# A change to a kernel

A Trainium2 kernel in Tile for eight cores. Each change is traced through the code before it is run; then its result is given, and at the end why.

## The inputs

From the reference program:

~~~python
D_MODEL = 1024
BATCH = 1
SEQ = 1024
DEPTH = 2
MEM_LEN = 256
BRANCH_WIDTH = D_MODEL // 2
N_BRANCH = 3
DA_QK_DIM = 64
DA_V_DIM = 2 * DA_QK_DIM
DA_WIDTH = BRANCH_WIDTH
DA_HEADS = DA_WIDTH // DA_V_DIM
DA_QK_WIDTH = 2 * DA_HEADS * DA_QK_DIM
RW_HEAD = 64
RW_WIDTH = BRANCH_WIDTH
RW_HEADS = RW_WIDTH // RW_HEAD
RW_DECAY_LORA = 64
RW_AAA_LORA = 64
RW_SHIFT_WIDTH = 3 * RW_WIDTH + RW_DECAY_LORA + RW_AAA_LORA
MU_SPLITS = (RW_WIDTH, 2 * RW_WIDTH, 3 * RW_WIDTH, 3 * RW_WIDTH + RW_DECAY_LORA)
CA_HEADS = 4
CA_WIDTH = BRANCH_WIDTH
CA_HEAD_DIM = CA_WIDTH // CA_HEADS
ROPE_THETA = 500000.0
ROPE_FRAC = 4
Q_BLOCK = 128
NORM_EPS = 1e-6
GN_EPS = 64e-5
IN_SIZES = (
    DA_QK_WIDTH, DA_QK_WIDTH, DA_WIDTH, DA_WIDTH,
    RW_WIDTH, RW_WIDTH, RW_WIDTH, RW_DECAY_LORA, RW_AAA_LORA,
    RW_WIDTH,
    CA_WIDTH, CA_WIDTH,
    N_BRANCH * D_MODEL,
)
IN_WIDTH = sum(IN_SIZES)
IN_SPLITS = tuple(sum(IN_SIZES[:i + 1]) for i in range(len(IN_SIZES) - 1))
def setup_float32(seed: int = 0) -> dict:
    key = jax.random.key(0)
    ks = jax.random.split(key, 24)
    L = DEPTH
    n = lambda k, shape, s: s * jax.random.normal(k, shape, jnp.float32)
    return {
        'x': n(ks[0], (BATCH, SEQ, D_MODEL), 1.0),
        'mem': n(ks[1], (BATCH, MEM_LEN, D_MODEL), 1.0),
        'norm_g': 1.0 + n(ks[2], (L, D_MODEL), 0.05),
        'mem_norm_g': 1.0 + n(ks[3], (L, D_MODEL), 0.05),
        'w_in': n(ks[4], (L, D_MODEL, IN_WIDTH), D_MODEL ** -0.5),
        'w_mem_kv': n(ks[5], (L, D_MODEL, 2 * CA_WIDTH), D_MODEL ** -0.5),
        'da_q_norm': 1.0 + n(ks[6], (L, DA_QK_DIM), 0.05),
        'da_k_norm': 1.0 + n(ks[7], (L, DA_QK_DIM), 0.05),
        'da_lambda': n(ks[8], (L, 4, DA_QK_DIM), 0.1),
        'da_subln': 1.0 + n(ks[9], (L, DA_V_DIM), 0.05),
        'rw_mu': jax.random.uniform(ks[10], (L, RW_SHIFT_WIDTH), jnp.float32),
        'rw_w0': -3.0 + n(ks[11], (L, RW_WIDTH), 1.0),
        'rw_w_up': n(ks[12], (L, RW_DECAY_LORA, RW_WIDTH), 0.1),
        'rw_a0': n(ks[13], (L, RW_WIDTH), 0.1),
        'rw_a_up': n(ks[14], (L, RW_AAA_LORA, RW_WIDTH), RW_AAA_LORA ** -0.5),
        'rw_k_k': 0.85 + n(ks[15], (L, RW_WIDTH), 0.05),
        'rw_k_a': 1.0 + n(ks[16], (L, RW_WIDTH), 0.05),
        'rw_r_k': n(ks[17], (L, RW_HEADS, RW_HEAD), 0.1),
        'rw_ln_g': 1.0 + n(ks[18], (L, RW_WIDTH), 0.05),
        'rw_ln_b': n(ks[19], (L, RW_WIDTH), 0.02),
        'ca_q_norm': 1.0 + n(ks[20], (L, CA_HEAD_DIM), 0.05),
        'ca_k_norm': 1.0 + n(ks[21], (L, CA_HEAD_DIM), 0.05),
        'w_branch': n(ks[22], (L, N_BRANCH, BRANCH_WIDTH, D_MODEL), BRANCH_WIDTH ** -0.5),
        'w_out': n(ks[23], (L, D_MODEL, D_MODEL), D_MODEL ** -0.5),
    }
def setup_float32(seed=0):
    import zlib
    import numpy as np
    out = dict(_drawn_inputs(seed))
    spreads = {}
    factors = {'mem_norm_g': 8.0,
     'da_q_norm': 3.146,
     'da_k_norm': 3.028,
     'da_lambda': 3.619,
     'da_subln': 3.262,
     'rw_a0': 3.156,
     'rw_k_k': 3.698,
     'rw_ln_b': 6.058,
     'ca_q_norm': 8.0,
     'ca_k_norm': 8.0}
    for name, (base, spread) in spreads.items():
        noise = np.random.default_rng([zlib.crc32(name.encode()), seed]).standard_normal(out[name].shape)
        drawn = base * np.exp(spread * noise) if base else spread * noise
        out[name] = __import__('jax').numpy.asarray(drawn.astype(out[name].dtype))
    for name, factor in factors.items():
        out[name] = (out[name] * factor).astype(out[name].dtype)
    return out
def setup_inputs():
    return {k: jnp.asarray(v).astype(jnp.bfloat16) for k, v in setup_float32(0).items()}
~~~

## The kernel

This version passes the check below. Parts that the changes do not touch are left out, as marked.

~~~python
import contextlib
import math
import ml_dtypes
import numpy as np
from concourse import bass, mybir
from concourse.libnrt import PhysicalAddress, get_dma_mask_from_physical, logical_to_physical_core_id
BF = mybir.dt.bfloat16
F16 = mybir.dt.float16
F32 = mybir.dt.float32
I32 = mybir.dt.int32
F32R = mybir.dt.float32r
AF = mybir.ActivationFunctionType
OP = mybir.AluOpType
AX = mybir.AxisListType
PSUM = bass.MemoryType.PSUM
DBG = [None]
ALL = ("core_a", "core_b", "hbm")
GROUPS = [list(range(8))]
NT = 8
NCH = 5
PSB = (2, 2, 2, 1, 1)
C = 64
LDC = -0.5 * math.exp(-0.5)
EPS = 1e-6
GN_EPS = 64e-5
# ... lines 26 to 42 left out
    def put(name, a):
        nonlocal off
        a = np.asarray(a, np.float32)
        assert a.shape[0] == 128
        cols[name] = (off, a.shape[1])
        parts.append(a)
        off += a.shape[1]
# ... lines 50 to 85 left out
LOCAL = (
# ... lines 87 to 89 left out
class Planner:
    LAT = {"PE": 0.2, "Activation": 0.1, "DVE": 0.13, "Pool": 0.15, "SP": 0.1}
    CHAIN = ("PE", "Activation", "DVE", "Pool")
    TICK, ENTRY = 3.413, 3060.0
    PACE, BULK, DEFER, CAP, HOLD = 1.0, 200, (), 0, ("local_lane",)
    def __init__(self, nc, tc):
        self.nc, self.tc = nc, tc
        self.slots = {}
        self.marks = []
    def pool(self, p, bufs):
        planner = self
        class Pool:
            def tile(self, shape, dt, name=None, tag=None, **kw):
                if tag is not None:
                    kw["tag"] = tag
                t = p.tile(shape, dt, name=name, **kw)
                planner.slots[t[:].tensor.name] = ((id(p), tag or name), kw.get("bufs", bufs))
                return t
        return Pool()
    def mark(self, name, l):
        self.marks.append((len(self.nc.cur_bb.bb.instructions), (name, l)))
# ... lines 111 to 130 left out
    def _cost(self, kind, eng, outs, ins):
        c, cols = self._base(kind, eng, outs, ins)
        if eng in ("DVE", "Activation") and outs:
            c += 0.063 * sum(1 for x in ins if x[5] == 1 and outs[0][5] > 1)
        return c, cols
# ... lines 136 to 155 left out
    def shape(self, ops, level):
        return level
    def run(self, psum, first, start=None):
        nc, tc = self.nc, self.tc
        self.psum = psum
        L = [i for i in nc.cur_bb.bb.instructions][first:]
        ops = []
        hist = {}
        manual = self.manual
        remote = None
        lastw = {}
# ... lines 167 to 169 left out
        for pos, i in enumerate(L, first):
# ... lines 171 to 204 left out
            if kind.startswith("InstRemote"):
                if remote is not None:
                    deps.setdefault(remote, False)
                remote = k
            if i.name in manual:
                deps[byname[manual[i.name]]] = True
            byname[i.name] = k
            cost, cols = (0.05, 0) if eng == "SP" or kind.startswith("InstRemote") or "DMA" in kind else self._cost(kind, eng, outs, ins)
# ... lines 213 to 229 left out
        def lag(a, b):
            if a["size"]:
                return a["size"] + 1.6
            if a["eng"] == b["eng"] and a["eng"] == "PE":
                return 0.0
            return self.LAT[a["eng"]]
# ... lines 236 to 395 left out
        for e in self.CHAIN:
            ks = order.get(e, [])
            for a, b in zip(ks, ks[1:]):
                tc.add_manual_dep(
# ... lines 400 to 404 left out
def i_out_names(i):
    return [a.bass_ap.tensor.name for a in i.outs if getattr(a, "bass_ap", None) is not None]
def kernel(tc, ins, outs):
    nc = tc.nc
    V, S, G, T = nc.vector, nc.scalar, nc.gpsimd, nc.tensor
# ... lines 410 to 416 left out
    w_in = ins["w_in"]
    plan = Planner(nc, tc)
    plan.manual, plan.last = {}, {}
    SYNC = mybir.DependencyInfo(mybir.DependencyClass.Sync, mybir.DependencyReason.DATA)
    def after(ins, name):
        tc.add_manual_dep(ins.ins, name, SYNC, reason="after the gather")
        plan.manual[ins.ins.name] = name
    with contextlib.ExitStack() as es:
        def sbuf(name, bufs):
            return plan.pool(es.enter_context(tc.sbuf_pool(name=name, bufs=bufs)), bufs)
        def psum(name, bufs):
            p = plan.pool(es.enter_context(tc.tile_pool(name=name, bufs=bufs, space=PSUM)), bufs)
            def make(dt=F32):
                t = p.tile([128, 512 if dt == F32 else 1024], dt, name=name)
                psums.add(t[:].tensor.name)
                return t
            return make
        psums = set()
        one = sbuf("one", 1)
        par = sbuf("par", 2)
        wk = sbuf("wk", 1)
# ... lines 438 to 445 left out
        ET = mybir.EngineType
# ... lines 447 to 449 left out
        cst = one.tile([128, cst_np.shape[1]], BF, name="cst")
        rope = one.tile([128, 2, NT, 8], F32, name="rope")
        x0 = one.tile([128, 1024], BF, name="x0")
        ld(out=x0[:], in_=ins["x"][0])
        lda(out=cst[:], in_=cst_d[:, :])
        def cc(name):
            o, n = cols[name]
            return cst[:, o : o + n]
        ident = cc("ident")
        ident32 = one.tile([128, 128], F32, name="ident32")
        cnt = one.tile([128, 4], F32, name="cnt")
        ident16 = one.tile([128, 128], F16, name="ident16")
        def bc8(ap2d, n=NT):
            return ap2d.unsqueeze(1).to_broadcast([ap2d.shape[0], n, ap2d.shape[1]])
        def bcl(ap2d, m):
            return ap2d.unsqueeze(2).to_broadcast([ap2d.shape[0], ap2d.shape[1], m])
        def fl(t):
            return t[:].rearrange("p a b -> p (a b)")
        def rsqrt(v, n, scale, eps, tag):
            h = sm.tile([128, n], F32, name="rs_h" + tag)
            y = sm.tile([128, n], F32, name="rs_y" + tag)
            t = sm.tile([128, n], F32, name="rs_t" + tag)
# ... lines 472 to 484 left out
        def load_params(l, ld, pid):
            q = {}
            def b(name, ap, n):
                t = par.tile([128, n], BF, name="p_" + name)
                ld(out=t[:], in_=ap.partition_broadcast(128))
                q[name] = t
            mu = par.tile([128, 2], BF, name="p_mu")
# ... lines 492 to 497 left out
            up = par.tile([128, 64], BF, name="p_up")
# ... lines 499 to 501 left out
            b0 = par.tile([128, 64], BF, name="p_b0")
# ... lines 503 to 510 left out
            qk = par.tile([128, 128], BF, name="p_qkg")
# ... lines 512 to 515 left out
            lam = par.tile([128, 4, 64], BF, name="p_lam")
# ... lines 517 to 519 left out
        def load_ng(l):
            t = par.tile([128, 1024], BF, name="p_ng")
            ld(out=t[:], in_=ins["norm_g"][l].partition_broadcast(128))
            return t
        def cs(dst, l, c0, n):
            ld(out=dst, in_=w_in[l, :, c0 if isinstance(c0, slice) else bass.ds(c0, n)].rearrange("(k p) c -> p k c", p=128))
        def load_rw_w(l):
            rw = one.tile([128, 8, 256], BF, name="w_rw")
            cs(rw[:, :, 0:128], l, slice(3584, 3712), 128)
            for i in range(2):
                cs(rw[:, :, 128 + i * 64 : 192 + i * 64], l, pid * 64 + (2048 + 512 * i), 64)
            return rw
        def load_da_w(l):
            da = one.tile([128, 8, 128], BF, name="w_da")
            cs(da[:, :, 0:64], l, pid * 64, 64)
            cs(da[:, :, 64:128], l, pid * 64 + 512, 64)
            return da
        order = []
        zoff = dict(zb=3712, za=1536, q=4224, zc=4736, va=1024, vb=3072)
        def w_chunk(l, n):
            if n in zoff:
                order.append(((l, n), w_in[l, :, zoff[n] : zoff[n] + 512], BF))
            elif n == "c" and l == 0:
                for i in range(2):
                    order.append(((l, "b", 2, i), ins["w_branch"][l, 2, 256 * i : 256 * i + 256], F32R))
            elif n in ("c", "a", "b"):
                order.append(((l, "b", "abc".index(n), 0), ins["w_branch"][l, "abc".index(n)], BF))
            else:
                order.append(((l, "g", n), w_in[l, :, 5248 + 512 * n : 5760 + 512 * n], BF))
# ... lines 549 to 561 left out
        def prefetch(upto):
            while len(loaded) < min(upto, len(order)):
                key, src, dt = order[len(loaded)]
                t = wch.tile([128, 4096 if dt == BF else 2048], dt, name="wch")
                i = (ld if dt == BF else G.dma_start)(
                    out=t[:].rearrange("p (k c) -> p k c", k=src.shape[0] // 128), in_=src.rearrange("(k p) c -> p k c", p=128)
                )
                if gate[0] is not None:
                    after(i, gate[0])
                    gate[0] = None
                loaded[key] = t
        hold = [0]
        def used(key):
            hold[0] = max(hold[0], keys.index(key) + 1 + NCH)
            prefetch(hold[0])
        def norm_and_send(x_ap, ng, l, w):
            junk = wk.tile([128, 1024], BF, name="junk", tag="dsq")
            ssq = sm.tile([128, 2], F32, name="ssq")
            for j in range(2):
                js = slice(j * 512, j * 512 + 512)
                S.activation(junk[:, js], x_ap[:, js], AF.Square, accum_out=ssq[:, j : j + 1])
            s1 = sm.tile([128, 1], F32, name="ssq1")
            V.tensor_tensor(s1[:], ssq[:, 0:1], ssq[:, 1:2], OP.add)
            rn = rsqrt(s1[:], 1, 1.0 / 1024, EPS, "1")
            h = wk.tile([128, 1024], F16, name="h", tag="cP")
            hl = one.tile([128, 8, 128], F16, name="hl")
            for j in range(2):
                js = slice(j * 512, j * 512 + 512)
                V.scalar_tensor_tensor(h[:, js], x_ap[:, js], rn[:, 0:1], ng[:, js], OP.mult, OP.mult)
                pt = ps_p(F16)
                for k in range(4):
                    T.transpose(pt[:, k * 128 : k * 128 + 128], h[:, j * 512 + k * 128 : j * 512 + k * 128 + 128], ident16[:])
                e = S.activation(hl[:, 4 * j : 4 * j + 4, :].rearrange("p a b -> p (a b)"), pt[:, 0:512], AF.Copy)
            hT = one.tile([128, 8, 1032], F16, name="hT")
            V.memset(hT[:, :, 7:8], 0.0)
            view = hT[:, :, 8:1032].rearrange("p k (r t) -> p k r t", r=8)
            with tc.collective(replica_groups=GROUPS, shared_outs=[view], sems=1) as co:
                (recv,) = co.sems
                co.remote_dma_broadcast_einops(view, hl[:], remote_sem=recv, repeat="R p k t -> S p k R t")
                co.wait_inc(recv, 16, acquire=[view])
            gate[0] = e.ins.name
            pl = ps_p()
            for k in range(8):
                T.matmul(pl[:, 0:128], w[:, k, 0:128], hl[:, k, :], start=k == 0, stop=k == 7)
            lol = one.tile([128, 128], F16, name="lol")
            S.activation(lol[:], pl[:, 0:128], AF.Copy)
            lo = one.tile([128, 1032], F16, name="lo")
            V.memset(lo[:, 7:8], 0.0)
            view = lo[:, 8:1032].rearrange("p (r t) -> p r t", r=8)
            with tc.collective(replica_groups=GROUPS, shared_outs=[view], sems=1) as co:
                (recv,) = co.sems
                co.remote_dma_broadcast_einops(view, lol[:], remote_sem=recv, repeat="R p t -> S p R t")
                co.wait_inc(recv, 16, acquire=[view])
            def low_part():
                h32 = wk.tile([128, 1024], F32, name="h32", tag="tg")
                hlo = wk.tile([128, 1024], F16, name="hlo", tag="cPT")
                V.scalar_tensor_tensor(h32[:], x_ap, rn[:, 0:1], ng[:], OP.mult, OP.mult)
                G.tensor_tensor(hlo[:], h32[:], h[:], OP.subtract)
                ll = one.tile([128, 8, 128], F16, name="ll")
                pt = ps_p(F16)
                for k in range(8):
                    T.transpose(pt[:, k * 128 : k * 128 + 128], hlo[:, k * 128 : k * 128 + 128], ident16[:])
                S.activation(fl(ll), pt[:], AF.Copy)
                return ll
            return (hT, lo), hl, low_part
        mem = {}
        def mem_load(gname):
            lg = (pid // 4)
            hd = (pid % 4)
            memt = wk.tile([128, 2, 1024], BF, name="memt", tag="xf")
            i = ld(out=memt[:], in_=ins["mem"][0].rearrange("(a p) d -> p a d", p=128))
            after(i, gname)
            g = wk.tile([128, 1024], BF, name="memg", tag="yT")
            ld(out=g[:], in_=ins["mem_norm_g"][bass.ds(lg, 1)][0].partition_broadcast(128))
            wkv = wk.tile([128, 8, 256], BF, name="wkv", tag="brA")
# ... lines 637 to 641 left out
            gq = wk.tile([128, 2, 128], BF, name="memgq")
# ... lines 643 to 645 left out
        def mem_lane():
            memt, g, wkv, gq = (mem[n] for n in ("memt", "g", "wkv", "gq"))
            ssq = sm.tile([128, 2], F32, name="mssq")
            mT = wk.tile([128, 8, 256], F16, name="mT", tag="brB")
            junk = wk.tile([128, 1024], BF, name="junk", tag="yc")
# ... lines 651 to 653 left out
            for a in range(2):
                h = wk.tile([128, 1024], F16, name="mh", tag=("cP", "cPT")[a])
                V.scalar_tensor_tensor(h[:], memt[:, a, :], rn[:, a : a + 1], g[:], OP.mult, OP.mult)
                pt = ps_p(F16)
                for j in range(8):
                    T.transpose(pt[:, j * 128 : j * 128 + 128], h[:, j * 128 : j * 128 + 128], ident16[:])
                S.activation(mT[:, :, a * 128 : a * 128 + 128], pt[:].rearrange("p (a b) -> p a b", a=8), AF.Copy)
            pk = ps_p()
            for a in range(2):
                for k in range(8):
                    T.matmul(pk[:, a * 256 : a * 256 + 256], mT[:, k, a * 128 : a * 128 + 128], wkv[:, k, :], start=k == 0, stop=k == 7)
            yield
            kv = wk.tile([128, 2, 256], F32, name="kv", tag="cqT")
            S.activation(kv[:].rearrange("p a b -> p (a b)"), pk[:], AF.Copy)
            ks = sm.tile([128, 2], F32, name="mks")
# ... lines 669 to 671 left out
            gg = wk.tile([128, 128], F32, name="gg")
            V.tensor_tensor(gg[:], gq[:, 0, :], gq[:, 1, :], OP.mult)
            kn = wk.tile([128, 2, 128], F32, name="kn", tag="cP")
            for a in range(2):
                V.scalar_tensor_tensor(kn[:, a, :], kv[:, a, 0:128], rk[:, a : a + 1], gg[:], OP.mult, OP.mult)
            snd = wk.tile([128, 512], F32R, name="memsnd", tag="yT")
# ... lines 678 to 683 left out
            allm = one.tile([128, 8, 512], F32R, name="allm")
            with tc.collective(replica_groups=GROUPS, shared_outs=[allm[:]], sems=1) as co:
                (recv,) = co.sems
                co.remote_dma_broadcast_einops(allm[:], snd[:], remote_sem=recv, repeat="R p f -> S p R f")
                co.wait_inc(recv, 16, acquire=[allm[:]])
            yield 0.3, 12.0
            flags["allm"] = allm
        flags = {}
        def rw_main(l, q, w, hT, res):
            hT, lo = hT
            f = fl
            mu32 = sm.tile([128, 2], F32, name="mu32")
            V.tensor_copy(mu32[:], q["mu"][:])
            om = sm.tile([128, 2], F32, name="om32")
            V.tensor_scalar(om[:], mu32[:], -1.0, 1.0, OP.mult, OP.add)
            lm = wk.tile([128, 1024], F16, name="lm", tag="pSa")
            V.tensor_scalar(lm[:], lo[:, 7:1031], mu32[:, 0:1], None, OP.mult)
            loT = wk.tile([128, 1024], BF, name="loT")
            V.scalar_tensor_tensor(loT[:], lo[:, 8:1032], om[:, 0:1], lm[:], OP.mult, OP.add)
            S.activation(loT[0:64, :], loT[0:64, :], AF.Tanh)
            pS = wk.tile([128, 1026], F32, name="pS", tag="pSb")
            V.memset(pS[:, 0:1], 0.0)
            rkT = wk.tile([128, 1024], BF, name="rkT")
            for hf in range(2):
                pw = ps_r()
                for k in range(8):
                    T.matmul(pw[:], w[:, k, 128:256], hT[:, k, 8 + 512 * hf : 520 + 512 * hf], start=k == 0, stop=k == 7)
                S.activation(pS[:, 1 + 512 * hf : 513 + 512 * hf], pw[:], AF.Copy, scale=mu32[:, 1:2])
                V.scalar_tensor_tensor(rkT[:, 512 * hf : 512 * hf + 512], pw[:], om[:, 1:2], pS[:, 512 * hf : 512 * hf + 512], OP.mult, OP.add)
                yield
            th = []
            for j in range(2):
# ... lines 716 to 726 left out
                t = wk.tile([128, NT, 64], F16 if j == 0 else BF, name="th%d" % j)
# ... lines 728 to 731 left out
            E = {}
# ... lines 733 to 736 left out
            rk = wk.tile([128, NT, 128], BF, name="rk")
# ... lines 738 to 742 left out
            for j, (n, pp, sc) in enumerate((("E1", pci, LDC), ("Ei", pci, -LDC), ("E0", pce, LDC))):
                E[n] = wk.tile([128, NT, 64], BF, name=n)
                S.activation(f(E[n]), pp[:], AF.Exp, scale=sc, bias=cnt[:, j : j + 1])
            yield 0.55, 0
            kk = wk.tile([128, NT, 64], BF, name="kk")
            kka = wk.tile([128, NT, 64], BF, name="kka", tag="RkT")
            k1 = wk.tile([128, NT, 64], BF, name="k1", tag="bon")
            G.tensor_tensor(kka[:], k, bc8(q["ka"][:]), OP.mult)
            G.tensor_tensor(k1[:], k, kka[:], OP.subtract)
            tmp = wk.tile([128, NT, 64], BF, name="tmp")
            V.tensor_tensor(kk[:], k, bc8(q["kk"][:]), OP.mult)
            V.tensor_tensor(tmp[:], kk[:], kk[:], OP.mult)
            s8 = sm.tile([128, NT], F32, name="s8")
# ... lines 756 to 758 left out
            cat = wk.tile([128, 4, NT, 64], BF, name="cat", tag="pSa")
            at, rt, bt, kt = (cat[:, j] for j in range(4))
            am = wk.tile([128, NT, 64], BF, name="am")
# ... lines 762 to 769 left out
            fch = wk.tile([128, NT], F32, name="fch")
# ... lines 771 to 773 left out
            ab = wk.tile([128, NT, 64], BF, name="ab", tag="k2")
            V.tensor_tensor(ab[:], am[:], kk[:], OP.mult)
            V.tensor_tensor(bt, ab[:], E["Ei"][:], OP.mult)
            xT = wk.tile([128, 4, 4, 128], BF, name="xT", tag="pSb")
            def tr2(js):
                pt = ps_r(BF)
                for d, j in enumerate(js):
                    for m in range(4):
                        T.transpose(
# ... lines 783 to 786 left out
                p4 = pt[:].rearrange("p (m d t) -> p m d t", m=4, d=2)
                if js == (0, 2):
                    V.tensor_copy(xT[:, :, 0, :], p4[:, :, 0, :])
                    S.activation(xT[:, :, 2, :], p4[:, :, 1, :], AF.Copy)
# ... lines 791 to 795 left out
            k2 = wk.tile([128, NT, 64], BF, name="k2", tag="k2b")
# ... lines 797 to 801 left out
            def chT(j, i, h):
                p = (i % 2) * 64
                return xT[p : p + 64, i // 2, j, h * 64 : h * 64 + 64]
            def chT2(i, h):
                p = (i % 2) * 64
                return xT[p : p + 64, i // 2, 0:2, h * 64 : h * 64 + 64]
            def amat(jl, jr, mname, name, tag=None):
                t = wk.tile([128, NT, 64], BF, name=name, tag=tag or name)
# ... lines 810 to 821 left out
            def amat2(jl, names):
                ts = [wk.tile([128, NT, 64], BF, name=n, tag=g) for n, g in names]
# ... lines 824 to 837 left out
            def v3(p):
                return p[:].rearrange("p (a b) -> p a b", a=NT)
            def masked(p, mname, name, tag=None):
                t = wk.tile([128, NT, 64], BF, name=name, tag=tag or name)
                V.tensor_tensor(t[:], v3(p), bc8(cc(mname)), OP.mult)
                return t
            LT = amat(2, 0, "m_su", "LT")
            D = amat(0, 2, "lv1", "D0")
            yield 1.1, 0
            DT = wk.tile([128, NT, 64], BF, name="DT0")
# ... lines 848 to 852 left out
            def plus(p, m):
                T.matmul(p[:], ident, m, start=True, stop=False, skip_group_check=True)
            def per_chunk(fn):
                for i in range(NT):
                    for h in range(2):
                        fn(i, slice(h * 64, h * 64 + 64), slice(i * 64, i * 64 + 64))
            v = res["v"]
            Z = wk.tile([128, NT, 128], BF, name="Z", tag="loT")
# ... lines 861 to 863 left out
            for s in (2, 4, 8, 16, 32):
                px = ps_r()
                per_chunk(lambda i, hs, fs: T.matmul(px[hs, fs], LT[hs, i, :], D[hs, i, :], start=True, stop=True))
                X = masked(px, "lv%d" % s, "X", "E1")
# ... lines 868 to 881 left out
                if s != 32:
# ... lines 883 to 885 left out
                    D2 = wk.tile([128, NT, 64], BF, name="D%d" % s, tag=("kk", "am")[s.bit_length() % 2])
                    V.tensor_copy(f(D2), pd[:])
                    D = D2
# ... lines 889 to 891 left out
                DT2 = wk.tile([128, NT, 64], BF, name="DT%d" % s, tag=("tmp", "th1")[s.bit_length() % 2])
# ... lines 893 to 896 left out
                DT = DT2
                yield (1.1, 0.3) if s != 32 else (0.55, 0.9)
            WU = wk.tile([128, NT, 128], BF, name="WU", tag="rkT")
# ... lines 900 to 911 left out
            PT = wk.tile([128, NT, 64], BF, name="PT", tag="Ei")
# ... lines 913 to 925 left out
            M = wk.tile([128, NT, 64], BF, name="M")
# ... lines 927 to 929 left out
            RW = wk.tile([128, NT, 64], BF, name="RW", tag="E0")
            def side():
                prw = ps_r()
                def rwm(i, hs, fs):
                    T.matmul(prw[hs, fs], WU[hs, i, 0:64], RbT[hs, i, :], start=True, stop=False)
                    T.matmul(prw[hs, fs], rt[hs, i, :], cc("id64")[hs], start=False, stop=True)
                def some(fn, i0):
                    for i in range(i0, i0 + 2):
                        for h in range(2):
                            fn(i, slice(h * 64, h * 64 + 64), slice(i * 64, i * 64 + 64))
# ... lines 940 to 944 left out
            tmp2 = wk.tile([128, NT, 64], BF, name="tmp2", tag="AkT")
            bon = wk.tile([128, NT, 64], BF, name="bon")
            G.tensor_tensor(tmp2[:], r, k2[:], OP.mult)
            G.tensor_tensor(tmp2[:], tmp2[:], bc8(q["rk"][:]), OP.mult)
            y = wk.tile([128, NT, 64], F32, name="y", tag="vT")
            ysq = wk.tile([128, NT, 64], BF, name="ysq", tag="D0")
            yb = wk.tile([128, NT, 64], BF, name="yb", tag="DT0")
            snd = wk.tile([128, NT, 64], BF, name="rwsnd", tag="LT")
            def gnorm(h0):
# ... lines 954 to 967 left out
                mean = sm.tile([128, 4], F32, name="mean")
# ... lines 969 to 975 left out
                var = sm.tile([128, 4], F32, name="var")
# ... lines 977 to 985 left out
            for c in range(1, 2 * NT - 1):
# ... lines 987 to 993 left out
                if c == 5:
                    bs = sm.tile([128, NT], F32, name="bs")
# ... lines 996 to 1010 left out
            rec = one.tile([128, NT, 64], BF, name="rwrec")
            with tc.collective(replica_groups=GROUPS, shared_outs=[rec[:]], sems=1) as co:
                (recv,) = co.sems
                co.remote_dma_broadcast_einops(rec[:], snd[:], remote_sem=recv, rearrange="R p S f -> S p R f")
                co.wait_inc(recv, 16, acquire=[rec[:]])
            res["rw"] = rec
            yield 0.5, 10.0
        def da_lane(l, q, wd, hT, res):
            hp = l == 0
            QD = F16 if hp else BF
            hT = hT[0]
            qk = wk.tile([128, NT, 2, 64], F32 if hp else BF, name="qk")
            vv = res["vv"]
            for i4 in range(2):
                pw = ps_d()
                for d in range(4):
                    i = 4 * i4 + d
                    for k in range(8):
                        T.matmul(pw[:, d * 128 : d * 128 + 128], hT[:, k, 8 + 128 * i : 136 + 128 * i], wd[:, k, :], start=k == 0, stop=k == 7)
                S.activation(qk[:, 4 * i4 : 4 * i4 + 4].rearrange("p a b c -> p (a b c)"), pw[:], AF.Copy)
            res["proj_done"] = True
            flags["dalo"] = True
            sq = wk.tile([128, 2 * NT, 64], BF, name="dsq")
            S.activation(sq[:].rearrange("p a b -> p (a b)"), qk[:].rearrange("p a b c -> p (a b c)"), AF.Square)
            ss = sm.tile([128, 2 * NT], F32, name="dss")
# ... lines 1036 to 1039 left out
            if hp:
                qn = wk.tile([128, NT, 2, 64], F16, name="qn")
# ... lines 1042 to 1044 left out
            if not hp:
                rq = sm.tile([128, NT], F32, name="drq")
                V.tensor_scalar(rq[:], rn2[:, :, 0], 0.125, None, OP.mult)
                V.tensor_tensor(qk[:, :, 1], qk[:, :, 1], bcl(rn2[:, :, 1], 64), OP.mult)
            rt = [wk.tile([128, NT, 8], F32, name="rope%d" % j) for j in range(4)]
# ... lines 1050 to 1060 left out
            qkT = wk.tile([64, 2, 1024], QD, name="qkT")
# ... lines 1062 to 1070 left out
            snd = wk.tile([128, NT, 128], BF, name="dasnd", tag="dsq")
            st = {}
            def score(i):
                n = (i + 1) * 128
                pss = []
                mx = sm.tile([128, 2], F32, name="dmx")
# ... lines 1077 to 1089 left out
                nb = sm.tile([128, 1], F32, name="dnb")
# ... lines 1091 to 1094 left out
                P = wk.tile([128, 1024], BF, name="dP", bufs=2)
                sums = sm.tile([128, 2], F32, name="dsum")
                for b, (ps_, w) in enumerate(pss):
                    S.activation(P[:, b * 512 : b * 512 + w], ps_[:, 0:w], AF.Exp, bias=nb[:], scale=0.125 if hp else rq[:, i : i + 1], accum_out=sums[:, b : b + 1])
                rs = sm.tile([128, 1], F32, name="drs", bufs=4)
# ... lines 1100 to 1104 left out
            def trans(i):
                n = (i + 1) * 128
                P = st[i][0]
# ... lines 1108 to 1110 left out
                PT = wk.tile([128, 1024], BF, name="dPT", bufs=2)
# ... lines 1112 to 1117 left out
            def pv(i):
                P, rs, PT = st.pop(i)
                po = ps_p()
                for j in range(i + 1):
                    T.matmul(po[:, 0:128], PT[:, j * 128 : j * 128 + 128], vv[:, j, 0:128], start=j == 0, stop=j == i)
                S.activation(snd[:, i, :], po[:, 0:128], AF.Copy, scale=rs[:])
                return 0.07 * (i + 1)
# ... lines 1125 to 1140 left out
            rec = one.tile([128, NT, 128], BF, name="darec")
            with tc.collective(replica_groups=GROUPS, shared_outs=[rec[:]], sems=1) as co:
                (recv,) = co.sems
                co.remote_dma_broadcast_einops(rec[:], snd[:], remote_sem=recv, rearrange="R p S f -> S p R f")
                co.wait_inc(recv, 16, acquire=[rec[:]])
            res["da"] = rec
            yield 0.3, 6.0
            res["da_here"] = True
        def chunk_w(key):
            prefetch(keys.index(key) + 1)
            return loaded[key]
        def v_lane(l, q, hl, res):
            snd = one.tile([128, 8, 192], F16, name="vsnd")
# ... lines 1154 to 1166 left out
            rec = one.tile([128, NT, 192], F16, name="vrec")
            with tc.collective(replica_groups=GROUPS, shared_outs=[rec[:]], sems=1) as co:
                (recv,) = co.sems
                co.remote_dma_broadcast_einops(rec[:], snd[:], remote_sem=recv, rearrange="R p S f -> S p R f")
                co.wait_inc(recv, 16, acquire=[rec[:]])
            res["vv"] = rec
            raw = rec[:, :, 128:192]
            om = sm.tile([128, 64], F32, name="omv")
            G.tensor_scalar(om[:], q["muv"][:], -1.0, 1.0, OP.mult, OP.add)
            vm = wk.tile([128, NT, 64], F16, name="vm", tag="tz")
            vo = wk.tile([128, NT, 64], F16, name="vo", tag="vT")
            V.tensor_tensor(vm[:], raw, bc8(q["muv"][:]), OP.mult)
            G.tensor_tensor(vo[:], raw, bc8(om[:]), OP.mult)
            pw = ps_g()
            T.matmul(pw[:], ident, fl(vo), start=True, stop=False, skip_group_check=True)
            T.matmul(pw[:], cc("shift"), fl(vm), start=False, stop=False, skip_group_check=True)
            T.matmul(pw[:, 64:512], cc("last"), fl(vm)[:, 0:448], start=False, stop=True, skip_group_check=True)
            v = res["v"] = wk.tile([128, NT, 64], BF, name="v")
            S.activation(fl(v), pw[:], AF.Copy)
            yield
        def local_lane(l, q, hl, ll, res):
            z = res["z"] = {}
            res["nl"] = lam_phase(l, q)
            tg = res["tg"] = wk.tile([128, 3072], BF, name="tg")
            for n in LOCAL[l]:
                if n == "c":
                    yield from attend_lane(l, q, res)
                    continue
                if n not in zoff:
                    w = chunk_w((l, "g", n))
                    pw = ps_g()
                    for k in range(8):
                        T.matmul(pw[:], hl[:, k, :], w[:, k * 512 : k * 512 + 512], start=k == 0, stop=k == 7)
                    used((l, "g", n))
                    S.activation(tg[:, n * 512 : n * 512 + 512], pw[:], AF.Tanh, scale=0.5)
                    continue
                w = chunk_w((l, n))
                hs = (hl, ll) if n == "q" and l == 0 else (hl,)
                pw = ps_g()
                for m, h in enumerate(hs):
                    for k in range(8):
                        T.matmul(pw[:], h[:, k, :], w[:, k * 512 : k * 512 + 512], start=k == 0 and m == 0, stop=k == 7 and m == len(hs) - 1)
                used((l, n))
                if n == "q":
                    res["qc"] = wk.tile([128, 512], F32, name="qc")
                    S.activation(res["qc"][:], pw[:], AF.Copy)
                else:
                    zd = F32 if n == "zc" and l == 0 else BF
                    t = wk.tile([128, 512], zd, name="tz")
                    S.activation(t[:], pw[:], AF.Tanh, scale=0.5)
                    z[n] = wk.tile([128, 512], zd, name="s" + n)
                    V.scalar_tensor_tensor(z[n][:], t[:], 1.0, pw[:], OP.add, OP.mult)
                if l == 0 and n == "zc":
                    res["next"] = load_da_w(1), load_rw_w(1), load_params(1, ld, pid), load_ng(1)
            res["szb"] = z["zb"]
        def attend_lane(l, q, res):
            qc, z = res["qc"], res["z"]
            allm = flags["allm"]
            szc = z["zc"]
            sq = wk.tile([128, 4, 128], BF, name="csq", tag="tz")
            S.activation(sq[:].rearrange("p a b -> p (a b)"), qc[:], AF.Square)
            ss = sm.tile([128, 4], F32, name="css")
            V.tensor_reduce(ss[:], sq[:], AX.X, OP.add)
            rq = rsqrt(ss[:], 4, 1.0 / 128, EPS, "4")
            V.tensor_scalar(rq[:], rq[:], 128.0 ** -0.5, None, OP.mult)
            pt = ps_c()
            for h in range(4):
                T.transpose(pt[:, h * 128 : h * 128 + 128], qc[:, h * 128 : h * 128 + 128], ident32[:])
            qT = wk.tile([128, 512], F32R, name="cqT")
            V.tensor_copy(qT[:], pt[:, 0:512])
            yield 0.55, 3.5
            y = wk.tile([128, 512], F32 if l == 0 else BF, name="yc")
            for h2 in range(2):
                ps_ = ps_c()
                for d in range(2):
                    h = 2 * h2 + d
                    T.matmul(ps_[:, d * 256 : d * 256 + 256], qT[:, h * 128 : h * 128 + 128], allm[:, 4 * l + h, 0:256], start=True, stop=True)
                mx = sm.tile([128, 2], F32, name="cmx")
                V.tensor_reduce(mx[:], ps_[:].rearrange("p (a b) -> p a b", a=2), AX.X, OP.max)
                nb = sm.tile([128, 2], F32, name="cnb")
                V.scalar_tensor_tensor(nb[:], mx[:], -1.0, rq[:, 2 * h2 : 2 * h2 + 2], OP.mult, OP.mult)
                P = wk.tile([128, 512], F32, name="cP")
                sums = sm.tile([128, 2], F32, name="csum")
                for d in range(2):
                    h = 2 * h2 + d
                    S.activation(P[:, d * 256 : d * 256 + 256], ps_[:, d * 256 : d * 256 + 256], AF.Exp, bias=nb[:, d : d + 1], scale=rq[:, h : h + 1], accum_out=sums[:, d : d + 1])
                rs = sm.tile([128, 2], F32, name="crs")
                V.reciprocal(rs[:], sums[:])
                V.tensor_scalar(rs[:], rs[:], 0.5, None, OP.mult)
                yield 0.35, 2.5
                pt = ps_c()
                for j in range(4):
                    T.transpose(pt[:, j * 128 : j * 128 + 128], P[:, j * 128 : j * 128 + 128], ident32[:])
                PT = wk.tile([128, 512], F32R, name="cPT")
                S.activation(PT[:], pt[:, 0:512], AF.Copy)
                yield 0.55, 0.8
                po = ps_c()
                for d in range(2):
                    h = 2 * h2 + d
                    for j in range(2):
                        T.matmul(
                            po[:, d * 128 : d * 128 + 128],
                            PT[:, d * 256 + j * 128 : d * 256 + j * 128 + 128],
                            allm[:, 4 * l + h, 256 + j * 128 : 384 + j * 128],
                            start=j == 0,
                            stop=j == 1,
                        )
                for d in range(2):
                    h = 2 * h2 + d
                    V.scalar_tensor_tensor(y[:, h * 128 : h * 128 + 128], po[:, d * 128 : d * 128 + 128], rs[:, d : d + 1], szc[:, h * 128 : h * 128 + 128], OP.mult, OP.mult)
                yield 0.5, 0
            res["acc"] = yield from branch(l, 2, y, res["tg"], None, ps_c)
        def da_out(l, q, res):
            z = res["z"]
            sza = z["za"]
            nl, fac = res["nl"]
            V.scalar_tensor_tensor(sza[:].rearrange("p (a b) -> p a b", a=4), sza[:].rearrange("p (a b) -> p a b", a=4), fac, bc8(q["sub"][:], 4), OP.mult, OP.mult)
            d4 = res["da"][:].rearrange("p (h c) f -> p h c f", c=2)
            o = wk.tile([128, 4, 128], F32, name="o", tag="qc")
            V.scalar_tensor_tensor(o[:], d4[:, :, 1, :], nl[:], d4[:, :, 0, :], OP.mult, OP.add)
            sq = wk.tile([128, 4, 128], BF, name="osq", tag="tz")
            S.activation(sq[:].rearrange("p a b -> p (a b)"), o[:].rearrange("p a b -> p (a b)"), AF.Square)
            ss = sm.tile([128, 4], F32, name="oss")
            V.tensor_reduce(ss[:], sq[:], AX.X, OP.add)
            rn = rsqrt(ss[:], 4, 1.0 / 128, EPS, "4")
            ya = wk.tile([128, 512], BF, name="ya", tag="cP")
            for h in range(4):
                V.scalar_tensor_tensor(ya[:, h * 128 : h * 128 + 128], o[:, h, :], rn[:, h : h + 1], sza[:, h * 128 : h * 128 + 128], OP.mult, OP.mult)
            yield 0, 6.0
            res["acc"] = yield from branch(l, 0, ya, res["tg"], res["acc"])
        def branch(l, n, y, tg, acc, ps=None):
            ps = ps or ps_p
            hp = l == 0 and n == 2
            yT = wk.tile([128, 512], F32R if hp else BF, name="yT")
            pt = ps(F32 if hp else BF)
            for j in range(4):
                T.transpose(pt[:, j * 128 : j * 128 + 128], y[:, j * 128 : j * 128 + 128], ident32[:] if hp else ident)
            V.tensor_copy(yT[:], pt[:, 0:512])
            yield 0.55 if hp else 0.3, 0.7
            AD = F32 if l == 0 else BF
            ws = [chunk_w((l, "b", n, i)) for i in range(2 if hp else 1)]
            wr = lambda k: ws[k // 2][:, (k % 2) * 1024 : (k % 2) * 1024 + 1024] if hp else ws[0][:, k * 1024 : k * 1024 + 1024]
            tmp = wk.tile([128, 1024], AD, name="brt", tag="brB") if acc is not None else None
            if acc is None:
                acc = wk.tile([128, 1024], AD, name="acc", tag="brA")
                first = True
            else:
                first = False
            for j in range(2):
                js = slice(j * 512, j * 512 + 512)
                pw = ps()
                for k in range(4):
                    T.matmul(pw[:], yT[:, k * 128 : k * 128 + 128], wr(k)[:, js], start=k == 0, stop=k == 3)
                    if k == 1:
                        yield 0.53, 0
                g = tg[:, n * 1024 + j * 512 : n * 1024 + j * 512 + 512]
                if first:
                    V.scalar_tensor_tensor(acc[:, js], g, 1.0, pw[:], OP.add, OP.mult)
                else:
                    V.scalar_tensor_tensor(tmp[:, js], g, 1.0, pw[:], OP.add, OP.mult)
                    V.tensor_tensor(acc[:, js], tmp[:, js], acc[:, js], OP.add)
                yield 0.53, 0
            for i in range(len(ws)):
                used((l, "b", n, i))
            return acc
        def lam_phase(l, q):
            lam_init = 0.8 - 0.6 * math.exp(-0.3 * l)
            t = sm.tile([128, 2, 64], F32, name="lt")
            l4 = q["lam"][:].rearrange("p (a b) c -> p a b c", a=2)
            V.tensor_tensor(t[:], l4[:, :, 0, :], l4[:, :, 1, :], OP.mult)
            s2 = sm.tile([128, 2], F32, name="ls")
            V.tensor_reduce(s2[:], t[:], AX.X, OP.add)
            e = sm.tile([128, 2], F32, name="le")
            S.activation(e[:], s2[:], AF.Exp)
            nl = sm.tile([128, 1], F32, name="lnl")
            V.tensor_tensor(nl[:], e[:, 1:2], e[:, 0:1], OP.subtract)
            V.tensor_scalar(nl[:], nl[:], -lam_init, None, OP.add)
            return nl, 0.5 * (1.0 - lam_init)
        def tail(l, x_ap, res, wo_extra):
            tg, acc = res["tg"], res["acc"]
            yb = wk.tile([128, 512], BF, name="ybl", tag="cPT")
            V.scalar_tensor_tensor(yb[:], res["rw"][:].rearrange("p a b -> p (a b)"), 0.5, res["szb"][:], OP.mult, OP.mult)
            if l == 0:
                dbg("ybl", yb[:])
            for _ in branch(l, 1, yb, tg, acc):
                pass
            hp = l == 0
            mT = wk.tile([128, 1024], F32R if hp else BF, name="mgT", tag="pSa")
            for j2 in range(2):
                pt = ps_r(F32 if hp else BF)
                for j in range(4):
                    T.transpose(pt[:, j * 128 : j * 128 + 128], acc[:, j2 * 512 + j * 128 : j2 * 512 + j * 128 + 128], ident32[:] if hp else ident)
                (V.tensor_copy if j2 == 0 else S.copy)(mT[:, j2 * 512 : j2 * 512 + 512], pt[:, 0:512])
            if hp:
                ws = [chunk_w((l, "o", i)) for i in range(2)]
                wr = lambda k: wo_extra[:, k * 1024 : k * 1024 + 1024] if k < 4 else ws[(k - 4) // 2][:, (k % 2) * 1024 : (k % 2) * 1024 + 1024]
            else:
                ws = [chunk_w((l, "o", i)) for i in range(2)]
                wr = lambda k: ws[k // 4][:, (k % 4) * 1024 : (k % 4) * 1024 + 1024]
            last = l == 1
            xn = one.tile([128, 1024], BF, name="xlast", tag="x0") if last else wk.tile([128, 1024], F32, name="xf")
            halves = []
            for j in range(2):
                js = slice(j * 512, j * 512 + 512)
                pw = ps_r()
                for k in range(8):
                    T.matmul(pw[:], mT[:, k * 128 : k * 128 + 128], wr(k)[:, js], start=k == 0, stop=k == 7)
                V.scalar_tensor_tensor(xn[:, js], pw[:], 0.5, x_ap[:, js], OP.mult, OP.add)
            return xn
        ng = load_ng(0)
        w_rw = load_rw_w(0)
        V.tensor_copy(ident32[:], ident)
        V.tensor_scalar(cnt[:], cc("cnt"), LDC, None, OP.mult)
        V.tensor_copy(ident16[:], ident)
        w_da = load_da_w(0)
        hT, hl, low = norm_and_send(x0[:], ng, 0, w_rw)
        ll = low()
        q = [load_params(0, ld, pid), None]
        ld(out=rope[:].rearrange("p a b c -> p (a b c)"), in_=rope_d[:, :])
        mem_load(gate[0])
        gate[0] = None
        prefetch(NCH)
        x_ap = x0
        w_da1 = w_rw1 = ng1 = None
        def run(lane):
            plan.mark(lane.__name__, l)
            for _ in lane:
                pass
        for l in range(2):
            res = {}
            run(v_lane(l, q[l], hl, res))
            if l == 0:
                run(mem_lane())
            run(da_lane(l, q[l], w_da, hT, res))
            run(rw_main(l, q[l], w_rw, hT, res))
            run(local_lane(l, q[l], hl, ll, res))
            run(da_out(l, q[l], res))
            wo_extra = None
            if l == 0:
                w_da, w_rw, q[1], ng = res["next"]
                wo_extra = one.tile([128, 4096], F32R, name="wo_extra", tag="hT")
                G.dma_start(out=wo_extra[:].rearrange("p (k c) -> p k c", k=4), in_=ins["w_out"][0, 0:512].rearrange("(k p) c -> p k c", p=128))
            plan.mark("tail", l)
            x_ap = tail(l, x_ap, res, wo_extra)
            if l == 0:
                dbg("x1", x_ap[:])
                hT, hl, _ = norm_and_send(x_ap[:], ng, 1, w_rw)
                for i in range(2):
                    used((0, "o", i))
        every = one.tile([128, 8, 1024], BF, name="every", tag="hT")
        G.memset(every[:], 0.0)
        with tc.collective(replica_groups=GROUPS, shared_outs=[every[:]], sems=2) as co:
            plan.run(psums, first)
            for arm in tc.SwitchCoreId([ET.Pool], n=128):
                rank = arm.logical % 8
                to = logical_to_physical_core_id(arm.logical - rank, arm.node_id_4, trn_type="TRN2")
                dst = PhysicalAddress.from_phys(to)
                masks = [
                    get_dma_mask_from_physical(logical_to_physical_core_id(arm.logical - rank + r, arm.node_id_4, trn_type="TRN2"), to)
                    for r in range(8)
                ]
                for j in range(2):
                    js = slice(j * 512, j * 512 + 512)
                    co.remote_dma(
                        every[:, rank, js], x_ap[:, js], remote_sem=co.sems[j], pid=dst.pnc, routing_id=dst.rid, dma_engine_mask=masks[rank]
                    )
                if rank == 0:
                    for j in range(2):
                        co.wait_inc(co.sems[j], sum(m.bit_count() for m in masks), acquire=[every[:, :, j * 512 : j * 512 + 512]])
            for j in range(2):
                js = slice(j * 512, j * 512 + 512)
                ld(out=out[0, :, js].rearrange("(r p) f -> p r f", p=128), in_=every[:, :, js])
        if DBG[0]:
            print("planned", plan.finish)
~~~

## The check

Each version is built for the chip and then run in the instruction-level simulator with its race detector on. The run must end, and the outputs must be finite and agree with the reference within bounds. A version can fail by a data race, a semaphore race, a deadlock, NaN or inf, wrong values, a read of memory that it has not written, or a refusal by the build. The simulator fills memory that was never written with NaN and refuses most reads of bytes that still belong to an earlier tile. Tile gives a tile its slot at its first write; tiles of one tag take their slots in the order in which the code first writes them, while other ready work may be reordered; a deadlock over slots is found when the kernel is built.

## Change 1, to the kernel above

~~~diff
--- before.py
+++ after.py
@@ -1370,7 +1370,10 @@
                 js = slice(j * 512, j * 512 + 512)
                 pw = ps_r()
                 for k in range(8):
-                    T.matmul(pw[:], mT[:, k * 128 : k * 128 + 128], wr(k)[:, js], start=k == 0, stop=k == 7)
+                    i = T.matmul(pw[:], mT[:, k * 128 : k * 128 + 128], wr(k)[:, js], start=k == 0, stop=k == 7)
+                    if (j, k) == (1, 0):
+                        plan.manual[i.ins.name] = prev
+                    prev = i.ins.name
                 V.scalar_tensor_tensor(xn[:, js], pw[:], 0.5, x_ap[:, js], OP.mult, OP.add)
             return xn
         ng = load_ng(0)
@@ -1414,7 +1417,6 @@
                 for i in range(2):
                     used((0, "o", i))
         every = one.tile([128, 8, 1024], BF, name="every", tag="hT")
-        G.memset(every[:], 0.0)
         with tc.collective(replica_groups=GROUPS, shared_outs=[every[:]], sems=2) as co:
             plan.run(psums, first)
             for arm in tc.SwitchCoreId([ET.Pool], n=128):
~~~

### Trace

1. Hunk one, in `tail`: each output matmul is bound to `i`, its name is kept in `prev`, and at `(j, k) == (1, 0)` the entry `plan.manual[i.ins.name] = prev` is stored. It touches the planner's dictionary and, through it, the order of PE work on two `ps_r` banks. Hunk two: `G.memset(every[:], 0.0)` goes. It touches `every`, [128, 8, 1024] BF in pool `one`, tag "hT", the source of the last two output loads.

2. Is `prev` bound when first read? At j=0, k=0 the test is false and `prev` is set. At j=0, k=7 it holds that matmul's name. At j=1, k=0 it is read before being replaced. The lambda `wr` takes its own `k`, and the comprehension `for i in range(2)` has its own scope. The names hold for both layers.

3. Can the new entry make a cycle or a missing key? `run` walks instructions in code order, with `if i.name in manual: deps[byname[manual[i.name]]] = True` and then `byname[i.name] = k`. The predecessor (0,7) is earlier in the list, so its key exists if both are in the walked block, and the edge points backward. Both matmuls are on PE, and the later one does not produce anything the earlier one needs. The operand `mT` is wholly written before either group. The edge agrees with program order, and the lines hold no reverse edge. How the `True` value is used further on is left out.

4. Does the edge alter PSUM accumulation? Each j has its own `pw = ps_r()` with start at k=0 and stop at k=7. Finishing group 0 before starting group 1 opens no second group inside a bank, so the Trainium skill's warning about two `first_mm` groups in one bank is not met. Closed.

5. Now the removed memset: who writes `every`? The sole remaining writer is `co.remote_dma(every[:, rank, js], x_ap[:, js], ..., pid=dst.pnc, routing_id=dst.rid, ...)`. The target comes from `to = logical_to_physical_core_id(arm.logical - rank, ...)`. For logical 0, rank 0, the target is 0; for logical 3, rank 3, it is 0; for logical 7, rank 7, it is 0. So all eight senders write core 0, slices 0 to 7, two halves each, and none writes into cores 1 to 7.

6. On core 0: eight ranks times 1024 columns cover 8 × 1024 × 2 = 16384 bytes per partition, the whole tile. `if rank == 0:` waits on each `co.sems[j]` for the sum of the mask bit counts, with `acquire` of that half. The two loads then read landed data, so core 0 does not need the zeros.

7. Is the slot on core 0 safe without the memset as first write? `rwrec`, `darec`, `vrec` and `allm` also receive with no local write beforehand, declared through `shared_outs`; `every` is declared the same way. The memset would have ordered after the readers of `hT`, and `shared_outs` is the remaining declaration that the tile is about to be received. The builder's inside is not printed, so this is not counted as a fault.

8. On cores 1 to 7: who writes the bytes read by `ld(out=out[0, :, js].rearrange(...), in_=every[:, :, js])`? This line stands after the `for arm` loop, at the level of the collective, under no rank condition, so every core issues it for j = 0 and 1. The wait lies only in the rank 0 arm. Before the change `G.memset(every[:], 0.0)` had filled all 16384 bytes on each core. After it, no printed line writes `every` on core 1, and likewise up to core 7.

9. What do those bytes hold? Tag "hT" in `one` has one buffer. The order of tenants is `hT` for layer 0, `wo_extra` (4096 × 4 = 16384 bytes), `hT` for layer 1 (8 × 1032 × 2 = 16512 bytes), then `every`. On cores 1 to 7 the region of `every` therefore still carries layer 1's `hT`, an earlier tile's data. Could another write in between replace it? `x_ap` comes from `xlast`, tag "x0", a different slot, so nothing does.

10. Might the garbage be harmless because only core 0's output counts? That would save the values, but the check refuses the read itself, before any comparison. This closes in the direction of failure.

11. Remaining places: the removed memset carried no explicit wait. PE, PSUM and semaphore counts are unchanged, and space does not grow.

12. Weighing: the matmul order is harmless. The output load of `every` on seven cores meets bytes that nothing wrote under that tile, on every schedule. The forecast is a refused read of another tile's data; stale finite values or a passing run are less likely, resting on how shared receive tiles are tracked.

Verdict before the run: it reads memory that it has not written, or goes out of bounds (chance of passing: 17 in 100).

### Result

The version read memory that it had not written, or went out of bounds.

~~~text
concourse.bass_interp.WorkerFailure: Worker process crashed during simulation: 2 (exit code 1), 3 (exit code 1), 4 (exit code 1), 5 (exit code 1), 6 (exit code 1)
Worker 2 raised RuntimeError: Attempt to read data for sbuf tensor every_3572 (id: 492) accessed memory that's potentially conflicting with
- wo_extra_1902 (line 105, id: 276)
- hT_1995 (line 105, id: 291)
~~~

## Why change 1 failed

Another version passed the same check. Against the failing version:

~~~diff
--- before.py
+++ after.py
@@ -1416,8 +1416,8 @@
                 hT, hl, _ = norm_and_send(x_ap[:], ng, 1, w_rw)
                 for i in range(2):
                     used((0, "o", i))
-        every = one.tile([128, 8, 1024], BF, name="every", tag="hT")
-        with tc.collective(replica_groups=GROUPS, shared_outs=[every[:]], sems=2) as co:
+        every = hT[0][:].bitcast(BF)[:, :, 8:1032]
+        with tc.collective(replica_groups=GROUPS, shared_outs=[every], sems=2) as co:
             plan.run(psums, first)
             for arm in tc.SwitchCoreId([ET.Pool], n=128):
                 rank = arm.logical % 8
~~~

The fault is the final read, `ld(out=out[0, :, js]..., in_=every[:, :, js])`, which every core issues because it stands after the `for arm` loop. All eight senders aim at `arm.logical - rank`, core 0 of the group, so on the other seven cores nothing writes `every`. The removed `G.memset(every[:], 0.0)` was their only write of that tile. Without it the bytes still carry the marks of earlier tenants of tag "hT", and the message names them: `wo_extra_1902` and `hT_1995`, read through `every_3572` on worker 2. Workers 2 to 6 are listed as crashed.

The rule, that most reads of bytes belonging to an earlier tile are refused, comes from the check's description, and the message shows that this read is one of them.

The repair `every = hT[0][:].bitcast(BF)[:, :, 8:1032]` makes `every` a view of the layer 1 `hT`. That tile was written on every core, by the gather into columns 8 to 1031, so the seven cores read that live tile's own bytes. Their output is still meaningless reinterpreted F16 data; the check is satisfied rather than the values made useful. Core 0's view is overwritten by the eight sends and waited for.

On a chip the seven cores would only store stale SBUF bytes into their own `out`, while core 0 reads landed data; by the code only the checker objects (not run).

The trace in hindsight. The forecast was right. Steps 5 and 8 decided it: all sends go to core 0, yet the load runs on every core. The recounts hold: 8 × 1024 × 2 = 16384 bytes for `every`, 4096 × 4 = 16384 for `wo_extra`, 8 × 1032 × 2 = 16512 for `hT`. Step 9 looked to the layer 1 `hT` as the earlier tile; the message names `wo_extra_1902` as well, which step 9 had listed as a tenant. By the printed lines layer 1 writes only columns 7 to 1031 of each `hT` row, so columns 0 to 6 were last written by `wo_extra`; step 9 did not note this. Step 12 left open whether `shared_outs` would count as a write on the seven cores; the message settles that it does not. Step 3 rested partly on left-out planner lines; the passing version's shown hunk leaves the matmul edge alone, so that edge does not break the check.

To carry over. When a memset of a receive buffer is removed, check on each core separately that a send reaches every byte that the core later reads, above all where sends target one core but the read runs on all.
